# A change to a kernel

A Trainium2 kernel in raw Bass. Each change is traced through the code before it is run; then its result is given, and at the end why.

## The inputs

From the reference program:

~~~python
D_MODEL = 1024
BATCH = 1
SEQ = 256
DEPTH = 2
GRID_W = 64
CTX_LEN = 256
HEAD_DIM = 64
ATTN_HEADS = 8
KV_HEADS = 2
Q_PER_KV = ATTN_HEADS // KV_HEADS
ATTN_WIDTH = ATTN_HEADS * HEAD_DIM
KV_WIDTH = KV_HEADS * HEAD_DIM
WINDOW = 128
BLOCK = 128
FOURIER_GROUPS = 4
FOURIER_GROUP_DIM = 64
FOURIER_WIDTH = FOURIER_GROUPS * FOURIER_GROUP_DIM
CONV_GROUPS = 4
CONV_WIDTH = 256
CONV_TAPS = 3
MIX_WIDTH = ATTN_WIDTH + FOURIER_WIDTH + CONV_WIDTH
PROJ_SIZES = (ATTN_WIDTH, KV_WIDTH, KV_WIDTH, ATTN_WIDTH,
              FOURIER_WIDTH, FOURIER_WIDTH,
              CONV_WIDTH, CONV_WIDTH, CONV_WIDTH, CONV_WIDTH)
PROJ_WIDTH = 2 * ATTN_WIDTH + 2 * KV_WIDTH + 2 * FOURIER_WIDTH + 4 * CONV_WIDTH
ROPE_FREQS = HEAD_DIM // 4
ROPE_BASE = 10000.0
NORM_EPS = 1e-6
N_EVEN = (DEPTH + 1) // 2
N_ODD = DEPTH // 2
N_MOD = 9
D_FF = 2816
EPS = 1e-6
DA_HEADS = 4
DA_HD = 64
DA_VD = 2 * DA_HD
ML_HEADS = 4
ML_QK = 64
ML_V = 128
ML_CONV = 3
GLA_HEADS = 4
GLA_K = 128
CHUNK = 64
def setup_inputs(seed=0):
    out = dict(first_inputs(seed))
    for name, value in second_inputs(seed + 1).items():
        if name != "x":
            out[name + "_2"] = value
    return out
def setup_inputs(seed=0):
    import zlib
    import numpy as np
    out = dict(_drawn_inputs(seed))
    spreads = {}
    factors = {'b_mod': 3.092,
     'sink': 21.561,
     'conv_b': 8.0,
     'mlstm_conv_b_2': 3.831,
     'mlstm_norm_g_2': 3.322}
    for name, (base, spread) in spreads.items():
        noise = np.random.default_rng([zlib.crc32(name.encode()), seed]).standard_normal(out[name].shape)
        drawn = base * np.exp(spread * noise) if base else spread * noise
        out[name] = jnp.asarray(drawn.astype(out[name].dtype))
    for name, factor in factors.items():
        out[name] = (out[name] * factor).astype(out[name].dtype)
    return out
~~~

## The kernel

This version passes the check below. Parts that the changes do not touch are left out, as marked.

~~~python
import math
from contextlib import ExitStack
import numpy as np
import concourse.bass as bass
from concourse import mybir
F32 = mybir.dt.float32
U32 = mybir.dt.uint32
F32R = mybir.dt.float32r
ALU = mybir.AluOpType
ACT = mybir.ActivationFunctionType
AX = mybir.AxisListType
P = 128
D = 1024
KC = D // P
SEQ = 256
CTX = 256
NT = SEQ + CTX
TT = NT // P
DEPTH = 2
EPS = 1e-6
BANK = 512
HD = 64
HEADS = 8
# ... lines 24 to 29 left out
DA_HEADS = 4
ML_HEADS = 4
GLA_HEADS = 4
CHUNK = 64
LAM_INIT = 0.8 - 0.6 * math.exp(-0.3 * 0)
GLA_TAU = 16.0
STAGE = 2
RING = 4
DEEP = 4
LEAD = 2
FH = FC // 2
SEG = 256
# ... lines 42 to 51 left out
        axis, half, f = (p % 64) // 32, (p % 32) // 16, p % 16
# ... lines 53 to 92 left out
        self.kind, self.rises, self.kw, self.start = kind, rises, kw, {}
    def at(self, name, k=0):
        return self.start.get(name, 0) + k
# ... lines 96 to 106 left out
def plan():
# ... lines 108 to 114 stand in the diff
        if hper:
            host = dict(queue[0])
            segs = hper * (n // 4)
            queue[0]["seg0"] += segs
            if queue[0]["seg0"] == queue[0]["segs"]:
# ... lines 120 to 126 stand in the diff
    def norm(mode, nt, n=0, **kw):
        r = {"ms_sum": 1, "rms_ready": 1, "diag_ready": 1, "rstd_ready": 1}
        if mode == "pre":
            r.update({"t_ready": KC, "hi_ready": KC, "h_ready": KC})
# ... lines 131 to 141 stand in the diff
        queue[0]["seg0"] += segs
        add("mod", {"mod_rows": segs, "mod_cols": segs, "mod_sum0": segs // 2, "mod_sum1": segs // 2,
                    "mod_kept": segs}, host=None, n=segs, **m)
    def modvec(block, l, parts=(0,)):
# ... lines 146 to 149 left out
    for l in range(DEPTH):
        both = l < DEPTH - 1
        nt = NT if both else SEQ
# ... lines 153 to 169 left out
        na, sets = 8 * tiles, tiles // 2
# ... lines 171 to 179 stand in the diff
        if both:
# ... lines 181 to 183 left out
    for l in range(DEPTH):
        last = l == DEPTH - 1
# ... lines 186 to 199 left out
        if l == 0:
            gemm(w, 0, 8, "copy", dst=0)
# ... lines 202 to 227 stand in the diff
    add("store", {"out_T": 4, "out_sb": 4})
# ... lines 229 to 234 left out
def build_program(nc, t, const, out):
    phases, total = plan()
    seen = {}
    with ExitStack() as stack:
# ... lines 239 to 245 stand in the diff
            base_of[name] = end
            end += 4 * n
        sb("stretch", [P, sum(sizes.values())])
        def over(name, base, at, shape, dt=F32):
            return nc.alloc_sbuf_tensor_at(name, shape, dt, offset=base_of[base] + 4 * at)
        resid = over("resid", "resid", 0, [P, KC, NT])
        big = over("big", "big", 0, [P, 24 * NT])
        big3 = big[:, :].rearrange("p (c n) -> p c n", n=NT)
        vtok = over("vtok", "vtok", 0, [P, TT, D])
        vda = over("vda", "vtok", 0, [P, TT, 4, P])
        vm = over("vm", "vtok", TT * 4 * P, [P, TT, 4, P + 1])
        hT = over("hT", "hT", 0, [P, KC, NT])
        mixT = over("mixT", "mixT", 0, [P, KC, NT])
        stage = over("stage", "stage", 0, [P, STAGE, KC, P])
# ... lines 260 to 265 stand in the diff
        g_lo = over("g_lo", "big", 12 * NT, [P, 12, NT], F32R)
        w_hi = over("w_hi", "scr", 0, [P, RING, KC, P], F32R)
# ... lines 268 to 271 left out
        rows1 = sb("rows1", [120, P])
# ... lines 273 to 279 stand in the diff
        epsc = sb("epsc", [P, 1])
# ... lines 281 to 284 left out
        gt = work[:, 3584:4096]
# ... lines 286 to 292 stand in the diff
        small = sb("small", [P, 256])
        wgate = sb("wgate", [P, KC, P])
        gateb = sb("gateb", [64, 2])
        wlr = sb("wlr", [P, KC, 64])
        wgla = sb("wgla", [64, GLA_HEADS * P])
        sems = {}
        def S(name):
            if name not in sems:
                sems[name] = stack.enter_context(nc.semaphore(name))
            return sems[name]
        def up(ins, name, times=1, by=1):
            seen[name] = seen.get(name, 0) + times * by
            return ins.then_inc(S(name), by)
# ... lines 306 to 314 left out
        ident = C("ident")
# ... lines 316 to 321 left out
        onesPP = ones[:, 0:P]
        xstage = vtok[:, :, :]
        G_PRE, G_POST, NORM_G, FINAL_G = 32, 48, 64, 112
        CONV_W, CONV_B, MCONV_W, MCONV_B, DIFF_G, ML_G, GLA_G, GLA_B = 0, 12, 16, 28, 32, 33, 37, 39
# ... lines 326 to 332 left out
        def evacuated(eng, p):
            for b in range(8):
                if p.at(f"bank_free{b}"):
                    eng.wait_ge(S(f"bank_free{b}"), p.at(f"bank_free{b}"))
            for name in ("mod_sum0", "mod_sum1", "mod_kept"):
                if p.at(name):
                    eng.wait_ge(S(name), p.at(name))
        def turns(eng, n, step, peel=False):
# ... lines 341 to 464 left out
        mm, tr = nc.tensor.matmul, nc.tensor.transpose
# ... lines 466 to 525 left out
        W_X = (("hi", "hi"), ("hi", "lo"), ("lo", "hi"))
        def pe_gemm(eng, p):
            k = p.kw
            a, b = k["tok"]
            ks, u0, per, step, evac = k["ks"], p.at("unit_done"), k["per"], k["step"], k["evac"]
            w_part = {"hi": w_hi, "lo": w_lo}
            x_part = {"hi": h_hi, "lo": h_lo} if k["src"] == "h" else {"hi": g_hi, "lo": g_lo}
# ... lines 533 to 544 stand in the diff
                    u = u0 + j * per + s
# ... lines 546 to 566 stand in the diff
# ... lines 567 to 634 left out
        def act_norm(eng, p):
# ... lines 636 to 640 left out
            if mode == "pre":
                m = 2 * p.kw["block"] + p.kw["l"]
                for c in range(KC):
                    eng.wait_ge(S("t_ready"), p.at("t_ready", c + 1))
                    for v in range(nt // SEQ):
                        sh = modT[m][:, p.kw["n"] * 24 + c, v:v + 1]
                        cols = slice(v * SEQ, (v + 1) * SEQ)
                        last = act(h_hi[:, c, cols], tnorm[:, c % 3, cols], ACT.Identity, bias=sh, scale=1.0)
                    up(last, "hi_ready")
        def act_split(eng, u, i=0, turn=0, rounds=1):
            slot, full, arrived, _ = arrival(u, i, turn)
            eng.wait_ge(full, arrived)
            if u >= RING:
# ... lines 654 to 666 stand in the diff
            n = b - a
            u0, per, step, evac = p.at("unit_done"), k["per"], k["step"], k["evac"]
            turn = per * step
            for i, js, rounds in turns(eng, k["n"], step, peel=k["peel"]):
                for j in js:
# ... lines 672 to 676 left out
                    if evac == "swiglu" and j % 2 == 0:
                        eng.wait_ge(S("unit_done"), i * turn + (u0 + j + 1))
# ... lines 679 to 704 left out
        V = nc.vector
        def link(ins):
            chain["dve"] += 1
            ins.then_inc(S("dve_chain"), 1)
            nc.vector.wait_ge(S("dve_chain"), chain["dve"])
# ... lines 710 to 806 left out
        def dve_split(eng, u, i=0, turn=0, rounds=1):
            eng.wait_ge(S("w_hi"), i * turn + (u + 1))
            up(V.tensor_tensor(w_lo[:, u % RING], arrival(u)[0], w_hi[:, u % RING].bitcast(F32), ALU.subtract), "w_ready", rounds)
# ... lines 810 to 820 stand in the diff
            n = b - a
            u0, per, step, evac = p.at("unit_done"), k["per"], k["step"], k["evac"]
            turn = per * step
            def evacuate(i, j, rounds):
                if evac in ("copy", "swiglu") and not k["sumsq"] and (j % 2) != (evac == "swiglu"):
                    return
                eng.wait_ge(S("unit_done"), i * turn + (u0 + j * per + per))
# ... lines 828 to 888 left out
        G = nc.gpsimd
        def plink(ins):
            chain["pool"] += 1
            ins.then_inc(S("pool_chain"), 1)
            G.wait_ge(S("pool_chain"), chain["pool"])
        def conv3(x, y, taps, w, bias, sets, done=None):
# ... lines 895 to 897 left out
            plink(G.tensor_scalar(tap2, x, w[2], None, ALU.mult))
# ... lines 899 to 910 stand in the diff
            return [(t_, h, 0 if t_ < 2 else SEQ, 4 if t_ < 2 else 2) for t_ in range(TT if p.kw["both"] else 2) for h in range(HEADS)]
        def pe_mix1(eng, p):
            l, sets = p.kw["l"], 2 if p.kw["both"] else 1
            items = items1(p)
            evacuated(eng, p)
# ... lines 916 to 956 left out
            def values(n):
# ... lines 958 to 960 left out
                if h == 0:
                    if t_ < 2:
                        eng.wait_ge(S("dft3_gated"), p.at("dft3_gated", 2))
                    else:
                        eng.wait_ge(S("att_kept"), p.at("att_kept", t_ - 1))
# ... lines 966 to 979 left out
            eng.wait_ge(S("att_kept"), p.at("att_kept", N // HEADS))
            for c in range(4):
                for t_ in range(N // HEADS):
                    last = tr(ps[:, c, t_ * P:t_ * P + P], atok1[:, t_, c * P:c * P + P], ident)
                up(last, "att_T")
        def act_mix1(eng, p):
            l, sets = p.kw["l"], 2 if p.kw["both"] else 1
# ... lines 987 to 1000 left out
            def exps(n):
# ... lines 1002 to 1008 left out
                if h == HEADS - 1:
                    eng.wait_ge(S("sink_args"), p.at("sink_args", t_ + 1))
# ... lines 1011 to 1018 left out
            for n in range(len(items)):
# ... lines 1020 to 1026 stand in the diff
            link(V.stream_shuffle(tmp, x, SWAP16))
# ... lines 1028 to 1030 left out
        def dve_mix1(eng, p):
# ... lines 1032 to 1042 left out
                up(V.tensor_tensor(mixT[:, 4 + c, 0:nt], ps[:, 6 + c, 0:nt], big3[:, 12 + c, 0:nt], ALU.mult), "dft3_gated")
# ... lines 1044 to 1053 left out
            def keep(t_):
                heads = slice(t_ * HEADS, (t_ + 1) * HEADS)
                eng.wait_ge(S("sink_exp"), p.at("sink_exp", t_ + 1))
                link(V.tensor_tensor(rsum[:, heads], rsum[:, heads], esink[:, heads], ALU.add))
                link(V.reciprocal(rsum[:, heads], rsum[:, heads]))
                eng.wait_ge(S("pv_done"), p.at("pv_done", HEADS * (t_ + 1)))
                up(V.tensor_tensor(atok1[:, t_, :].rearrange("p (h e) -> p h e", e=HD), ps[:, 6 + t_ % 2, :].rearrange("p (h e) -> p h e", e=HD),
# ... lines 1061 to 1072 stand in the diff
            evacuated(eng, p)
# ... lines 1074 to 1081 left out
            up(G.tensor_tensor(mixT[:, 6:8, 0:nt], hT[:, 6:8, 0:nt], big3[:, 20:22, 0:nt], ALU.mult), "conv_done")
# ... lines 1083 to 1090 stand in the diff
        mtok = big3[:, 0:4, :].rearrange("p t (h e) -> p t h e", h=4)
        grow = [hT[0:64, i, :] for i in range(4)]
        acol, ecol = hT[:, 5, 0:256], hT[:, 6, 0:256]
        ssq = small[:, 168:200]
        dcol = small[:, 200:204]
        items2 = [(h, qt) for h in range(DA_HEADS) for qt in range(TT)]
# ... lines 1097 to 1108 stand in the diff
                k0, kt = keys2(qt)
# ... lines 1110 to 1200 left out
            for h in range(ML_HEADS):
                eng.wait_ge(S("mem_normed"), p.at("mem_normed", h + 1))
                for tile in range(TT):
                    last = tr(ps[:, 4 + h, tile * P:tile * P + P], mtok[:, tile, h, :], ident)
                up(last, "mem_T")
        def act_even(eng, p):
            evacuated(eng, p)
            eng.wait_ge(S("lam_e"), p.at("lam_e", 1))
            up(act(small[:, 162:164], small[:, 160:162], ACT.Exp), "lam_ready")
# ... lines 1210 to 1254 left out
            def square_mem(h):
                eng.wait_ge(S("mem_done"), p.at("mem_done", 2 * h + 2))
                for tile in range(TT):
# ... lines 1258 to 1260 left out
                    act(junk, mtok[:, tile, h, :], ACT.Square, accum_out=ssq[:, 16 + 4 * tile + h:17 + 4 * tile + h]).then_inc(S("act_chain"), 1)
            for j in range(8):
# ... lines 1263 to 1269 left out
                for a in range(2):
                    act(decay[:, j % 2, a, 0, :], dargs[:, j % 2, a, 0, :], ACT.Exp, bias=a_of(a))
# ... lines 1272 to 1277 stand in the diff
            square_mem(3)
            eng.wait_ge(S("act_chain"), chain["act"])
# ... lines 1280 to 1286 stand in the diff
            eng.wait_ge(S("gate_rows"), p.at("gate_rows", 1))
# ... lines 1288 to 1382 left out
            args(0)
# ... lines 1384 to 1389 stand in the diff
                    memory(j - 1)
# ... lines 1391 to 1394 left out
            rs = ssq[:, 16:32].rearrange("p (t h) -> p t h", h=4)
# ... lines 1396 to 1406 stand in the diff
            eng.wait_ge(S("gate_rows"), p.at("gate_rows", 1))
# ... lines 1408 to 1412 left out
            rs = ssq[:, 0:16].rearrange("p (t h) -> p t h", h=4)
            up(G.tensor_tensor(atok, atok, rs.unsqueeze(3).broadcast_to([P, TT, 4, P]), ALU.mult), "att_normed")
        lrT = scr[0:64, 0:512]
# ... lines 1416 to 1430 stand in the diff
                    eng.wait_ge(S("z_sb"), p.at("z_sb", i - 3))
# ... lines 1432 to 1434 left out
            for i, (d, h) in enumerate(STREAMS):
                eng.wait_ge(S("ckd"), p.at("ckd", i + 1))
                if i >= 4:
                    eng.wait_ge(S("ckd_sb"), p.at("ckd_sb", i - 3))
# ... lines 1439 to 1441 left out
            for i, (d, h) in enumerate(STREAMS):
                eng.wait_ge(S("ckd_sb"), p.at("ckd_sb", i + 1))
# ... lines 1444 to 1448 left out
            for i, (d, h) in enumerate(STREAMS):
                eng.wait_ge(S("x_in"), p.at("x_in", i + 1))
                eng.wait_ge(S("xkd_sb"), p.at("xkd_sb", i - 3)) if i >= 4 else eng.wait_ge(S("ckd_sb"), p.at("ckd_sb", 8))
# ... lines 1452 to 1454 left out
                eng.wait_ge(S("a_sb"), p.at("a_sb", i - 3)) if i >= 4 else eng.wait_ge(S("st_sb"), p.at("st_sb", 8))
# ... lines 1456 to 1458 left out
                up(last, "a_done")
# ... lines 1460 to 1495 stand in the diff
                alink(act(e, z, ACT.Abs))
                alink(act(e, e, ACT.Exp, scale=-1.0))
                up(act(e, e, ACT.Ln, bias=1.0), "la_ln")
            for i in range(8):
                eng.wait_ge(S("cums"), p.at("cums", i + 1))
                up(act(ckd[:, i, :], big3[:, 16 + i, SEQ:NT], ACT.Exp, bias=bend[:, i:i + 1], scale=-1.0 / GLA_TAU), "c_exp")
            for i in range(8):
                eng.wait_ge(S("ckd_T"), p.at("ckd_T", i + 1))
                up(act(ckdT[:, i, :], ps[:, i % 4, 0:SEQ], ACT.Copy), "ckd_sb")
            for i in range(8):
# ... lines 1506 to 1524 stand in the diff
                eng.wait_ge(S("z_done"), p.at("z_done", i + 1))
                up(V.tensor_scalar(big3[:, 16 + i, :], ps[:, 1 + i % 4, :], cols2[:, GLA_B + i:GLA_B + i + 1], None, ALU.add), "z_sb")
            for d in range(2):
# ... lines 1528 to 1530 left out
                for h in range(GLA_HEADS):
                    i = 4 * d + h
                    back = slice(None, None, -1) if d else slice(None)
                    bc, bx = big3[:, 16 + i, SEQ:NT], big3[:, 16 + i, 0:SEQ]
                    V.tensor_tensor_scan(bc[:, back], ones[:, 0:SEQ], bc[:, back], 0.0, ALU.mult, ALU.add)
                    link(V.tensor_tensor_scan(bx[:, back], restart[:, d, :][:, back], bx[:, back], 0.0, ALU.mult, ALU.add))
# ... lines 1537 to 1550 stand in the diff
                V.tensor_tensor(mixT[:, i, SEQ:NT], big3[:, 4 + h, 0:SEQ], mixT[:, i, SEQ:NT], ALU.mult)
                up(V.tensor_tensor(hT[:, i, 0:SEQ], big3[:, 4 + h, 0:SEQ], hT[:, i, 0:SEQ], ALU.mult), "x_in")
            for i, (d, h) in enumerate(STREAMS):
                eng.wait_ge(S("a_done"), p.at("a_done", i + 1))
# ... lines 1555 to 1590 stand in the diff
        @block.tensor
        def _(eng):
            run(eng, {"setup": pe_setup, "constants": pe_constants, "load": pe_load, "mod": pe_mod, "norm": pe_norm, "gemm": pe_gemm,
# ... lines 1594 to 1604 stand in the diff
# ... lines 1605 to 1645 left out
~~~

## The check

Each version is built for the chip and then run in the instruction-level simulator with its race detector on. The run must end, and the outputs must be finite and agree with the reference within bounds. A version can fail by a data race, a semaphore race, a deadlock, NaN or inf, wrong values, a read of memory that it has not written, or a refusal by the build. The simulator fills memory that was never written with NaN and refuses most reads of bytes that still belong to an earlier tile.

## Change 1, to the kernel above

~~~diff
--- before.py
+++ after.py
@@ -108,7 +108,7 @@
     ph = []
     def add(kind, rises, **kw):
         ph.append(Phase(kind, rises, **kw))
-    def gemm(w, col0, n, evac, tok=(0, NT), src="h", ks=(KC,), row0=0, fed=True, peel=False, sumsq=None, hper=0, **kw):
+    def gemm(w, col0, n, evac, tok=(0, NT), src="h", ks=(KC,), row0=0, fed=True, peel=False, sumsq=None, hper=0, order=tuple(range(KC)), **kw):
         per = 2 if evac == "tok" else len(ks)
         r = gemm_rises(n, per, evac, fed, sumsq)
         host = None
@@ -120,7 +120,7 @@
                 queue.pop(0)
             assert not queue or queue[0]["seg0"] < queue[0]["segs"]
             r.update({"mod_rows": segs, "mod_cols": segs, "mod_sum0": segs // 2, "mod_sum1": segs // 2, "mod_kept": segs})
-        add("gemm", r, hper=hper, host=host, w=w, col0=col0, n=n, evac=evac, tok=tok, src=src, ks=ks,
+        add("gemm", r, hper=hper, host=host, order=order, w=w, col0=col0, n=n, evac=evac, tok=tok, src=src, ks=ks,
             per=per, step=2 if evac == "tok" else 4, row0=row0, fed=fed, peel=peel or not fed, sumsq=sumsq, **kw)
     def squares(nt, after):
         add("squares", {"sq_ready": KC, "sq_used": KC, "sums_clear": 1}, nt=nt, after=after)
@@ -131,11 +131,9 @@
         else:
             r["normed"] = KC * (nt // SEQ)
         add("norm", r, mode=mode, nt=nt, n=n, **kw)
-    def feed(after=()):
-        add("feed", {"w_hi": LEAD, "w_ready": LEAD}, after=after)
-    def mixsplit(nt, *after):
-        feed(after)
-        add("mixsplit", {"hi_ready": KC, "h_ready": KC}, nt=nt)
+    def feed():
+        add("feed", {"w_hi": LEAD, "w_ready": LEAD})
+    out_rises = {"hi_ready": KC, "h_ready": KC, "w_hi": LEAD, "w_ready": LEAD}
     queue = [dict(block=b, l=l, seg0=0, segs=(3, 9)[b] * D // SEG) for b in range(2) for l in range(DEPTH)]
     def mod(segs):
         m = dict(queue[0])
@@ -171,9 +169,8 @@
         add("mix1", {"v_T": 1, "v_sb": 1, "k_swapped": 1, "roped": 1, "gates_done": 1, "scores_ready": na, "negmax_ready": na,
                      "probs_raw": na, "probsT_done": na, "probsT_sb": na, "pv_done": na, "sink_args": tiles, "sink_exp": tiles,
                      "att_kept": tiles, "att_T": 4, "att_gated": 4, "dft1": 2 * sets, "dft1_sb": 2 * sets, "dft2": 2, "dft2_sb": 2,
-                     "dft3": 2, "dft3_gated": 2, "conv_done": 1}, l=l, both=both)
-        mixsplit(nt, "att_gated", "conv_done")
-        gemm(("w_out", l), 0, 8, "copy", tok=(0, nt), dst=0, sumsq="big", hper=2)
+                     "dft3": 2, "dft3_gated": 2, "conv_done": 1, **out_rises}, l=l, both=both)
+        gemm(("w_out", l), 0, 8, "copy", tok=(0, nt), dst=0, sumsq="big", hper=2, order=(4, 5, 6, 7, 0, 1, 2, 3))
         if both:
             modvec(0, l, (1,))
         norm("post", nt, block=0, l=l)
@@ -202,26 +199,26 @@
             gemm(w, 1024, 2, "tok", dst="vda")
             gemm(w, 1536, 4, "copy", dst=8)
             gemm(w, 2048, 2, "tok", dst="vm")
+            add("presplit", {"small_hi": 1, "small_lo": 1}, l=l)
             gemm(w, 2560, 4, "copy", dst=12, fed=False)
             add("even", {"gate_rows": 1, "gate_bias": 1, "gate_ln": 1, "rows_ready": 1, "lam_e": 1, "lam_ready": 1, "roped2": 1,
                          "scores_ready": 32, "negmax_ready": 16, "probs_raw": 32, "probs_ready": 16, "probsT_done": 16, "probsT_sb": 16,
                          "pv_done": 16, "att_evac": 16, "att_sq": 16, "conv_lin": 1, "conv_silu": 1, "ones_set": 1,
                          "acol_T": 1, "acol_sb": 1, "ecol_sb": 1, "bcast": 8, "args": 8, "decay": 8, "qk_done": 4, "weighted": 8,
                          "numden": 8, "mem_done": 8, "roots": 2, "rstds": 2, "att_normed": 1, "mem_normed": 4,
-                         "att_T": 4, "mem_T": 4, "osig": 1, "mix_done": 8}, l=l)
-            mixsplit(NT, "mix_done")
+                         "att_T": 4, "mem_T": 4, "osig": 1, "mem_gated": 4, **out_rises}, l=l)
             gemm(("even_w_out_2", 0), 0, 8, "resid", l=l, g=1, sumsq="resid")
         else:
             gemm(w, 0, 4, "copy", tok=(0, SEQ), dst=0)
             gemm(w, 512, 4, "copy", dst=4)
             gemm(w, 1024, 4, "tok", dst="vtok")
+            add("presplit", {"small_hi": 1, "small_lo": 1}, l=l)
             gemm(w, 2048, 8, "copy", tok=(0, SEQ), dst=8, fed=False)
             add("odd", {"lr_done": 1, "lr_sb": 1, "z_done": 8, "z_sb": 8, "la_ln": 2, "cums": 8,
-                        "c_exp": 8, "ckd": 8, "ckd_T": 8, "ckd_sb": 8, "st_done": 8, "st_sb": 8,
-                        "x_exp": 8, "x_in": 8, "xkd_T": 8, "xkd_sb": 8, "a_done": 8, "a_sb": 8,
-                        "u_done": 24, "u_sb": 24, "o_done": 1, "o_sb": 4, "r_silu": 1, "hsq": 4, "hsum": 4, "hms": 4, "hrms": 4,
-                        "mix_done": 4}, l=l)
-            mixsplit(SEQ, "mix_done")
+                        "c_exp": 8, "ckd": 8, "ckd_T": 8, "ckd_sb": 8, "st_done": 8, "st_sb": 8, "masked": 1,
+                        "x_exp": 8, "e_exp": 1, "x_in": 8, "xkd_T": 8, "xkd_sb": 8, "a_done": 8, "a_sb": 8,
+                        "u_done": 24, "u_sb": 24, "o_done": 4, "r_silu": 1, "o_sq": 8, "o_roots": 1, "o_normed": 4, "o_T": 8,
+                        "o_gated": 8, **out_rises}, l=l)
             gemm(("odd_w_out_2", 0), 0, 8, "resid", tok=(0, SEQ), l=l, g=1, sumsq="resid")
         ffn(1, SEQ if last else NT, (0, 0, 0, 0) if last else (2, 4, 2, 4))
     norm("final", SEQ)
@@ -239,7 +236,8 @@
         def sb(name, shape, dt=F32):
             return stack.enter_context(nc.sbuf_tensor(name, shape, dt))
         sizes = {"resid": KC * NT, "big": 24 * NT, "hT": KC * NT, "mixT": KC * NT, "vtok": TT * D + TT * ML_HEADS, "stage": STAGE * KC * P,
-                 "scr": 2 * RING * KC * P, "modw": 2 * KC * SEG}
+                 "scr": 2 * RING * KC * P, "modw": 2 * KC * SEG,
+                 "wfbd": 4 * P, "svec": 2 * KC * 32}
         base_of = {}
         end = -(-nc.sbuf_base // 32) * 32
         for name, n in sizes.items():
@@ -260,6 +258,8 @@
         scr = over("scr", "scr", 0, [P, 2 * RING * KC * P])
         modw = over("modw", "modw", 0, [P, 2, KC, SEG])
         deep = over("deep", "modw", 0, [P, DEEP, KC, P])
+        wgate_p = [over(f"wgate_{n}", "big", (20 + 2 * i) * NT, [P, KC, P], F32R) for i, n in enumerate(("hi", "lo"))]
+        wlr_p = [over(f"wlr_{n}", at, 0, [P, KC, 64], F32R) for n, at in (("hi", "wfbd"), ("lo", "svec"))]
         h_hi = over("h_hi", "hT", 0, [P, KC, NT], F32R)
         h_lo = over("h_lo", "mixT", 0, [P, KC, NT], F32R)
         g_hi = over("g_hi", "big", 0, [P, 12, NT], F32R)
@@ -273,7 +273,7 @@
         rows2 = sb("rows2", [47, P])
         cols1 = sb("cols1", [P, 120])
         cols2 = sb("cols2", [P, 47])
-        svec = sb("svec", [P, 2, KC, 32])
+        svec = over("svec", "svec", 0, [P, 2, KC, 32])
         modT = [sb(f"modT{i}", [P, 24 if i < 2 else 72, 2]) for i in range(4)]
         modA = [sb(f"modA{i}", [P, 2 if i < 2 else 6, KC, 2]) for i in range(4)]
         ps = stack.enter_context(nc.psum_tensor("ps", [P, 8, BANK], F32))
@@ -286,7 +286,7 @@
         tnorm = work[:, 2560:4096].rearrange("p (s n) -> p s n", n=NT)
         rstd = ps[:, 7, :]
         ones = sb("ones", [P, SEQ])
-        wfbd = sb("wfbd", [P, 4, P])
+        wfbd = over("wfbd", "wfbd", 0, [P, 4, P])
         sinkb = sb("sinkb", [P, DEPTH * HEADS])
         nsink = sb("nsink", [P, DEPTH * HEADS])
         dlam = sb("dlam", [P, 4 * HD])
@@ -533,12 +533,13 @@
             x_ready, x_chunks = ("h_ready", KC) if k["src"] == "h" else ("g_ready", FH)
             def weights(i, u):
                 eng.wait_ge(S("w_ready"), i * (step * per) + (u + 1))
-            def operand(x):
-                eng.wait_ge(S(x_ready), p.at(x_ready) - x_chunks + x + 1)
-            def chunk(j, u, c, x):
+            order = k["order"]
+            def operand(n):
+                eng.wait_ge(S(x_ready), p.at(x_ready) - x_chunks + n + 1)
+            def chunk(j, u, c, x, first, final):
                 for wp, xp in W_X:
                     last = mm(ps[:, j, 0:b - a], w_part[wp][:, u % RING, c, :], x_part[xp][:, x, a:b],
-                              start=x == 0 and wp == xp, stop=x == sum(ks) - 1 and wp == "lo")
+                              start=first and wp == xp, stop=final and wp == "lo")
                 return last
             def product(i, j, rounds):
                 for s, kc in enumerate(ks):
@@ -546,21 +547,22 @@
                     weights(i, u)
                     if s == 0:
                         eng.wait_ge(S(f"bank_free{j}"), p.at(f"bank_free{j}") + i)
-                    for c in range(kc):
+                    for n in range(kc):
+                        c = order[n] if per == 1 else n
                         x = sum(ks[:s]) + c
                         if j == 0:
-                            operand(x)
-                        last = chunk(j, u, c, x)
+                            operand(sum(ks[:s]) + n)
+                        last = chunk(j, u, c, x, s + n == 0, s == per - 1 and n == kc - 1)
                     up(last, "unit_done", rounds)
             def product_pair(i, rounds):
                 for j in range(2):
                     weights(i, u0 + j)
                     eng.wait_ge(S(f"bank_free{j}"), p.at(f"bank_free{j}") + i)
-                for x in range(KC):
-                    operand(x)
+                for n, x in enumerate(order):
+                    operand(n)
                     for j in range(2):
-                        last = chunk(j, u0 + j, x, x)
-                        if x == KC - 1:
+                        last = chunk(j, u0 + j, x, x, n == 0, n == KC - 1)
+                        if n == KC - 1:
                             up(last, "unit_done", rounds)
             def token_pair(i, j, rounds):
                 u = u0 + 2 * j
@@ -654,13 +656,16 @@
                 eng.wait_ge(S("unit_done"), i * turn + (u - RING + 1))
             up(act(w_hi[:, u % RING], slot, ACT.Copy), "w_hi", rounds)
         def act_feed(eng, p):
-            for name in p.kw["after"]:
-                eng.wait_ge(S(name), p.at(name))
             for s in range(LEAD):
                 act_split(eng, p.at("unit_done") + s)
-        def act_mixsplit(eng, p):
-            for c in range(KC):
-                up(act(h_hi[:, c, 0:p.kw["nt"]], mixT[:, c, 0:p.kw["nt"]], ACT.Copy), "hi_ready")
+        def act_high(p, c, x, nt, **kw):
+            up(act(h_hi[:, c, 0:nt], x, ACT.Copy, **kw), "hi_ready")
+        def act_presplit(eng, p):
+            if p.kw["l"]:
+                eng.wait_ge(S("mod_rows"), p.at("mod_rows"))
+            w, parts = (wlr, wlr_p) if p.kw["l"] else (wgate, wgate_p)
+            eng.wait_ge(S("unit_done"), p.at("unit_done"))
+            up(act(parts[0][:, :, :], w[:, :, :], ACT.Copy), "small_hi")
         def act_gemm(eng, p):
             k = p.kw
             a, b = k["tok"]
@@ -810,11 +815,13 @@
         def dve_feed(eng, p):
             for s in range(LEAD):
                 dve_split(eng, p.at("unit_done") + s)
-        def dve_mixsplit(eng, p):
-            for c in range(KC):
-                eng.wait_ge(S("hi_ready"), p.at("hi_ready", c + 1))
-                x = mixT[:, c, 0:p.kw["nt"]]
-                up(V.tensor_tensor(h_lo[:, c, 0:p.kw["nt"]], x, h_hi[:, c, 0:p.kw["nt"]].bitcast(F32), ALU.subtract), "h_ready")
+        def dve_low(eng, p, n, c, nt):
+            eng.wait_ge(S("hi_ready"), p.at("hi_ready", n + 1))
+            up(V.tensor_tensor(h_lo[:, c, 0:nt], mixT[:, c, 0:nt], h_hi[:, c, 0:nt].bitcast(F32), ALU.subtract), "h_ready")
+        def dve_presplit(eng, p):
+            w, parts = (wlr, wlr_p) if p.kw["l"] else (wgate, wgate_p)
+            eng.wait_ge(S("small_hi"), p.at("small_hi", 1))
+            up(V.tensor_tensor(parts[1][:, :, :], w[:, :, :], parts[0][:, :, :].bitcast(F32), ALU.subtract), "small_lo")
         def dve_gemm(eng, p):
             k = p.kw
             a, b = k["tok"]
@@ -899,12 +906,11 @@
             plink(G.tensor_tensor(y[:, :, 1:SEQ], y[:, :, 1:SEQ], tap0[:, :, 0:SEQ - 1], ALU.add))
             ins = G.tensor_tensor(y[:, :, 0:SEQ - 1], y[:, :, 0:SEQ - 1], tap2[:, :, 1:SEQ], ALU.add)
             up(ins, done) if done else plink(ins)
-        probs = scr[:, 0:2048].rearrange("p (s k) -> p s k", k=512)
-        probsT = scr[:, 2048:3072].rearrange("p (s b q) -> p s b q", s=2, b=4)
+        probs = vtok[:, :, P:P + 512]
+        probsT = vtok[:, :, P + 512:P + 512 + 2 * P].rearrange("p b (s q) -> p s b q", s=2)
         dftU = scr[:, 4096:6144].rearrange("p (g k) -> p g k", k=512)
         dftF = scr[:, 6144:7168].rearrange("p (c n) -> p c n", n=NT)
-        kswap = scr[:, 7168:7680]
-        tapped = scr[:, 7680:8192]
+        kswap, tapped = big3[:, 22, :], big3[:, 23, :]
         atok1 = hT[:, 0:4, :]
         nmx, nm, rsum, esink = (small[:, 32 * i:32 * i + 32] for i in range(4))
         def items1(p):
@@ -1020,7 +1026,18 @@
                 exps(n)
                 if n:
                     keep_T(n - 1)
+                if n == HEADS - 1:
+                    eng.wait_ge(S("dft3_gated"), p.at("dft3_gated", 2))
+                    act_feed(eng, p)
+                if n == HEADS + 3:
+                    eng.wait_ge(S("conv_done"), p.at("conv_done", 1))
+                    for c in range(4, KC):
+                        act_high(p, c, mixT[:, c, 0:nt], nt)
             keep_T(len(items) - 1)
+            eng.wait_ge(S("att_T"), p.at("att_T", 4))
+            for c in range(4):
+                eng.wait_ge(S("att_gated"), p.at("att_gated", c + 1))
+                act_high(p, c, mixT[:, c, 0:nt], nt)
         def rotary(chunks, n, tmp, name):
             shape = [P, n, SEQ]
             x, tmp = chunks[:, :, 0:SEQ], tmp.rearrange("p (c n) -> p c n", n=SEQ)
@@ -1061,12 +1078,20 @@
                                    rsum[:, heads].unsqueeze(2).broadcast_to([P, HEADS, HD]), ALU.mult), "att_kept")
             for n in range(len(items)):
                 maxima(n)
+                if n == HEADS + 2:
+                    dve_feed(eng, p)
+                if n == HEADS + 5:
+                    for c in range(4, KC):
+                        dve_low(eng, p, c - 4, c, nt)
                 if n >= HEADS and n % HEADS == 4:
                     keep(n // HEADS - 1)
             keep(len(items) // HEADS - 1)
             for c in range(4):
                 eng.wait_ge(S("att_T"), p.at("att_T", c + 1))
                 up(V.tensor_tensor(mixT[:, c, 0:nt], ps[:, c, 0:nt], big3[:, 6 + c, 0:nt], ALU.mult), "att_gated")
+                if c:
+                    dve_low(eng, p, 3 + c, c - 1, nt)
+            dve_low(eng, p, 7, 3, nt)
         def pool_mix1(eng, p):
             l, sets = p.kw["l"], 2 if p.kw["both"] else 1
             nt = sets * SEQ
@@ -1083,8 +1108,8 @@
         probs2 = scr[:, 0:3072].rearrange("p (s k) -> p s k", k=512)
         wT = scr[:, 3072:4096].rearrange("p (s k) -> p s k", k=512)
         rot = scr[:, 4096:6144]
-        junk = scr[:, 4096:4224]
-        decay = scr[:, 4224:7296].rearrange("p (s t r q) -> p s t r q", s=2, t=2, r=3)
+        junk = hT[:, 7, 0:P]
+        decay = big[:, 4 * NT:10 * NT].rearrange("p (s t r q) -> p s t r q", s=2, t=2, r=3)
         dargs = mixT[:, 0:4, :].rearrange("p (s t) (r q) -> p s t r q", s=2, r=2)
         convt = mixT[:, 6:8, :]
         atok = big3[:, 20:24, :].rearrange("p t (h e) -> p t h e", h=4)
@@ -1097,12 +1122,17 @@
         N2 = len(items2)
         def keys2(qt):
             return (0, 4) if qt < 2 else (SEQ, 2)
+        def narrow(eng, p, out, parts):
+            eng.wait_ge(S("small_lo"), p.at("small_lo"))
+            x = {"hi": h_hi, "lo": h_lo}
+            w = {"hi": parts[0], "lo": parts[1]}
+            for k in range(KC):
+                for wp, xp in W_X:
+                    last = mm(out, w[wp][:, k, :], x[xp][:, k, :], start=k == 0 and wp == xp, stop=k == KC - 1 and wp == "lo")
+            return last
         def pe_even(eng, p):
             evacuated(eng, p)
-            for k in range(KC):
-                for part in (h_hi, h_lo):
-                    last = mm(ps[:, 6, :], wgate[:, k, :], part[:, k, :].bitcast(F32), start=k == 0 and part is h_hi, stop=k == KC - 1 and part is h_lo)
-            up(last, "gate_rows")
+            up(narrow(eng, p, ps[:, 6, :], wgate_p), "gate_rows")
             eng.wait_ge(S("roped2"), p.at("roped2", 1))
             def scores(i):
                 h, qt = items2[i]
@@ -1272,6 +1302,8 @@
                     act(decay[:, j % 2, a, 1, :], ps[:, 3 + j % 2, 0:SEQ], ACT.Exp, bias=a_of(2 + a), scale=-1.0)
                     last = act(decay[:, j % 2, a, 2, :], dargs[:, j % 2, a, 1, :], ACT.Exp, bias=a_of(2 + a))
                 up(last, "decay")
+                if j == 1:
+                    act_feed(eng, p)
                 if j in (3, 5, 7):
                     square_mem((j - 3) // 2)
             up(act(big3[:, 12:16, :], big3[:, 12:16, :], ACT.Sigmoid), "osig")
@@ -1280,7 +1312,10 @@
             roots(1)
             for h in range(DA_HEADS):
                 eng.wait_ge(S("att_T"), p.at("att_T", h + 1))
-                up(act(mixT[:, h, :], ps[:, h, :], ACT.Copy, scale=small[:, 165:166]), "mix_done")
+                act_high(p, h, ps[:, h, :], NT, scale=small[:, 165:166])
+            for h in range(ML_HEADS):
+                eng.wait_ge(S("mem_gated"), p.at("mem_gated", h + 1))
+                act_high(p, 4 + h, mixT[:, 4 + h, :], NT)
         def dve_even(eng, p):
             evacuated(eng, p)
             rotary(big3[:, 0:8], 8, rot, "roped2")
@@ -1384,6 +1419,8 @@
             args(1)
             for j in range(8):
                 weighted(j)
+                if j == 2:
+                    dve_feed(eng, p)
                 if j + 2 < 8:
                     args(j + 2)
                 if j:
@@ -1396,11 +1433,17 @@
             for h in range(ML_HEADS):
                 m = mtok[:, :, h, :]
                 up(V.tensor_tensor(m, m, rs[:, :, h].unsqueeze(2).broadcast_to([P, TT, P]), ALU.mult), "mem_normed")
+            for h in range(DA_HEADS):
+                eng.wait_ge(S("hi_ready"), p.at("hi_ready", h + 1))
+                up(V.scalar_tensor_tensor(h_lo[:, h, :], ps[:, h, :], small[:, 165:166], h_hi[:, h, :].bitcast(F32), ALU.mult, ALU.subtract), "h_ready")
             eng.wait_ge(S("osig"), p.at("osig", 1))
             for h in range(ML_HEADS):
                 eng.wait_ge(S("mem_T"), p.at("mem_T", h + 1))
                 up(V.scalar_tensor_tensor(mixT[:, 4 + h, :], ps[:, 4 + h, :], cols2[:, ML_G + h:ML_G + h + 1], big3[:, 12 + h, :], ALU.mult, ALU.mult),
-                   "mix_done")
+                   "mem_gated")
+                if h:
+                    dve_low(eng, p, 3 + h, 3 + h, NT)
+            dve_low(eng, p, 7, 7, NT)
         def pool_even(eng, p):
             evacuated(eng, p)
             up(G.memset(vm[:, :, :, P:P + 1], 1.0), "ones_set")
@@ -1416,15 +1459,14 @@
         ckd = scr[:, 512:2560].rearrange("p (i n) -> p i n", n=SEQ)
         ckdT = scr[:, 2560:4608].rearrange("p (i n) -> p i n", n=SEQ)
         state = scr[:, 4608:6656].rearrange("p (i n) -> p i n", n=SEQ)
-        amask = scr[:, 0:2048].rearrange("p (i n) -> p i n", n=SEQ)
+        amask = big3[:, 8:16, SEQ:NT]
+        otok = big[:, 16 * NT:20 * NT].rearrange("p (a h e) -> p a h e", a=2, h=GLA_HEADS)
+        ojunk = big[:, 20 * NT:20 * NT + SEQ]
         bend, blast, eblast = small[:, 0:8], small[:, 32:64], small[:, 64:96]
         STREAMS = [(d, h) for d in range(2) for h in range(GLA_HEADS)]
         def pe_odd(eng, p):
             evacuated(eng, p)
-            for k in range(KC):
-                for part in (h_hi, h_lo):
-                    last = mm(ps[0:64, 0, :], wlr[:, k, :], part[:, k, :].bitcast(F32), start=k == 0 and part is h_hi, stop=k == KC - 1 and part is h_lo)
-            up(last, "lr_done")
+            up(narrow(eng, p, ps[0:64, 0, :], wlr_p), "lr_done")
             eng.wait_ge(S("lr_sb"), p.at("lr_sb", 1))
             for i, (d, h) in enumerate(STREAMS):
                 if i >= 4:
@@ -1460,36 +1502,34 @@
             eng.wait_ge(S("xkd_sb"), p.at("xkd_sb", 8))
             eng.wait_ge(S("a_sb"), p.at("a_sb", 8))
             for i, (d, h) in enumerate(STREAMS):
-                for half in range(2):
-                    for a in range(2):
-                        mm(ps[:, h, half * SEQ + a * P:half * SEQ + a * P + P], vtok[:, a, h * SEQ + half * P:h * SEQ + half * P + P],
-                           amask[:, i, a * P:a * P + P], start=d + half + a == 0, stop=False, skip_group_check=True)
+                for a in range(2):
+                    mm(ps[:, h, a * SEQ:a * SEQ + SEQ], amask[:, i, a * P:a * P + P], vtok[:, a, h * SEQ:h * SEQ + SEQ],
+                       start=d + a == 0, stop=False, skip_group_check=True)
             for st in range(4):
                 for i, (d, h) in enumerate(STREAMS):
                     c = 3 - st if d else st
                     r, a, n = slice(64 * (c % 2), 64 * (c % 2) + 64), c // 2, 8 * st + i
                     if st:
                         eng.wait_ge(S("u_sb"), p.at("u_sb", n - 7))
-                    for half in range(2):
-                        last = mm(ps[:, h, half * SEQ + c * CHUNK:half * SEQ + c * CHUNK + CHUNK], state[:, i, half * P:half * P + P],
-                                  mixT[:, i, c * CHUNK:c * CHUNK + CHUNK], start=False, stop=True, skip_group_check=True)
+                    last = mm(ps[r, h, a * SEQ:a * SEQ + SEQ], mixT[:, i, c * CHUNK:c * CHUNK + CHUNK], state[:, i, :],
+                              start=False, stop=True, skip_group_check=True)
                     if st < 3:
                         if n >= 4:
                             eng.wait_ge(S("u_sb"), p.at("u_sb", n - 3))
                         up(mm(ps[:, 4 + n % 4, 0:SEQ], hT[r, i, SEQ + a * P:SEQ + a * P + P], vtok[r, a, h * SEQ:h * SEQ + SEQ],
                               start=True, stop=True), "u_done")
-            up(last, "o_done")
+                    elif d:
+                        up(last, "o_done")
             for h in range(GLA_HEADS):
-                eng.wait_ge(S("hsq"), p.at("hsq", h + 1))
+                eng.wait_ge(S("o_normed"), p.at("o_normed", h + 1 if h < 2 else 4))
                 for half in range(2):
-                    last = mm(ps[:, 4 + h, 0:SEQ], onesPP, hT[:, h, half * SEQ:half * SEQ + SEQ], start=half == 0, stop=half == 1)
-                up(last, "hsum")
-            eng.wait_ge(S("mix_done"), p.at("mix_done", 4))
+                    for a in range(2):
+                        last = tr(ps[:, (4 + 2 * h + half) % 8, a * P:a * P + P], otok[:, a, h, half * P:half * P + P], ident)
+                    up(last, "o_T")
         def act_odd(eng, p):
             evacuated(eng, p)
             eng.wait_ge(S("lr_done"), p.at("lr_done", 1))
             up(act(lrT, ps[0:64, 0, :], ACT.Copy), "lr_sb")
-            up(act(big3[:, 8:16, 0:SEQ], big3[:, 8:16, 0:SEQ], ACT.Silu), "r_silu")
             for d in range(2):
                 eng.wait_ge(S("z_sb"), p.at("z_sb", 4 * d + 4))
                 z, e = big3[:, 16 + 4 * d:20 + 4 * d, :], hT[:, 4 * d:4 * d + 4, :]
@@ -1506,19 +1546,25 @@
                 b = big3[:, 16 + i, 0:SEQ]
                 act(mixT[:, i, 0:SEQ], b, ACT.Exp, scale=1.0 / GLA_TAU)
                 act(mixT[:, i, SEQ:NT], b, ACT.Exp, scale=-1.0 / GLA_TAU)
-                for c in range(4):
-                    cols = slice(c * CHUNK, (c + 1) * CHUNK)
-                    act(hT[:, i, cols], b[:, cols], ACT.Exp, bias=blast[:, 4 * i + c:4 * i + c + 1], scale=-1.0 / GLA_TAU)
-                up(act(eblast[:, 4 * i:4 * i + 4], blast[:, 4 * i:4 * i + 4], ACT.Exp), "x_exp")
+                up(act(hT[:, i, 0:SEQ], hT[:, i, 0:SEQ], ACT.Exp), "x_exp")
+            up(act(eblast, blast, ACT.Exp), "e_exp")
             for i in range(8):
                 eng.wait_ge(S("xkd_T"), p.at("xkd_T", i + 1))
                 up(act(hT[:, i, SEQ:NT], ps[:, i % 4, 0:SEQ], ACT.Copy), "xkd_sb")
+            up(act(big3[:, 8:16, 0:SEQ], big3[:, 8:16, 0:SEQ], ACT.Silu), "r_silu")
             for h in range(GLA_HEADS):
-                eng.wait_ge(S("o_sb"), p.at("o_sb", h + 1))
-                up(act(hT[:, h, :], big3[:, 4 + h, :], ACT.Square), "hsq")
-            for h in range(GLA_HEADS):
-                eng.wait_ge(S("hms"), p.at("hms", h + 1))
-                up(act(hT[:, 4 + h, 0:SEQ], hT[:, 4 + h, 0:SEQ], ACT.Sqrt), "hrms")
+                eng.wait_ge(S("o_done"), p.at("o_done", h + 1))
+                for a in range(2):
+                    n = 2 * h + a
+                    if n:
+                        eng.wait_ge(S("o_sq"), p.at("o_sq", n))
+                    up(act(ojunk, ps[:, h, a * SEQ:a * SEQ + SEQ], ACT.Square, accum_out=ssq[:, n:n + 1]), "o_sq")
+            eng.wait_ge(S("o_sq"), p.at("o_sq", 8))
+            up(act(ssq[:, 0:8], ssq[:, 0:8], ACT.Sqrt, scale=1.0 / (2 * P), bias=epsc[:, :]), "o_roots")
+            act_feed(eng, p)
+            for c in range(KC):
+                eng.wait_ge(S("o_gated"), p.at("o_gated", c + 1))
+                act_high(p, c, mixT[:, c, 0:SEQ], SEQ)
         def dve_odd(eng, p):
             evacuated(eng, p)
             for i in range(8):
@@ -1537,14 +1583,17 @@
                     end = bc[:, 0:1] if d else bc[:, SEQ - 1:SEQ]
                     ends = bx.rearrange("p (c k) -> p c k", k=CHUNK)[:, :, 0 if d else CHUNK - 1]
                     V.tensor_scalar(blast[:, 4 * i:4 * i + 4], ends, 1.0 / GLA_TAU, None, ALU.mult)
-                    up(V.tensor_scalar(bend[:, i:i + 1], end, 1.0 / GLA_TAU, None, ALU.mult), "cums")
+                    link(V.tensor_scalar(bend[:, i:i + 1], end, 1.0 / GLA_TAU, None, ALU.mult))
+                    up(V.scalar_tensor_tensor(hT[:, i, 0:SEQ].rearrange("p (c k) -> p c k", k=CHUNK), bx.rearrange("p (c k) -> p c k", k=CHUNK),
+                                              -1.0 / GLA_TAU, blast[:, 4 * i:4 * i + 4].unsqueeze(2).broadcast_to([P, 4, CHUNK]),
+                                              ALU.mult, ALU.add), "cums")
             for i, (d, h) in enumerate(STREAMS):
                 eng.wait_ge(S("c_exp"), p.at("c_exp", i + 1))
                 up(V.tensor_tensor(ckd[:, i, :], ckd[:, i, :], big3[:, 4 + h, SEQ:NT], ALU.mult), "ckd")
             for i in range(8):
                 eng.wait_ge(S("st_done"), p.at("st_done", i + 1))
                 up(V.tensor_copy(state[:, i, :], ps[:, 4 + i % 4, 0:SEQ]), "st_sb")
-            link(V.memset(amask[:, :, :], 0.0))
+            eng.wait_ge(S("masked"), p.at("masked", 1))
             for i, (d, h) in enumerate(STREAMS):
                 eng.wait_ge(S("x_exp"), p.at("x_exp", i + 1))
                 V.scalar_tensor_tensor(mixT[:, i, 0:SEQ], big3[:, h, 0:SEQ], P ** -0.5, mixT[:, i, 0:SEQ], ALU.mult, ALU.mult)
@@ -1555,36 +1604,37 @@
                 up(V.copy_predicated(amask[:, i, :].rearrange("p (a q) -> p a q", a=2),
                                      gmask[:, d, :].bitcast(U32).unsqueeze(1).broadcast_to([P, 2, P]),
                                      ps[:, 4 + i % 4, 0:SEQ].rearrange("p (a q) -> p a q", a=2)), "a_sb")
+            eng.wait_ge(S("e_exp"), p.at("e_exp", 1))
             for st in range(3):
                 for i, (d, h) in enumerate(STREAMS):
                     c, n = 3 - st if d else st, 8 * st + i
                     eng.wait_ge(S("u_done"), p.at("u_done", n + 1))
                     up(V.scalar_tensor_tensor(state[:, i, :], state[:, i, :], eblast[:, 4 * i + c:4 * i + c + 1], ps[:, 4 + n % 4, 0:SEQ],
                                               ALU.mult, ALU.add), "u_sb")
-            eng.wait_ge(S("o_done"), p.at("o_done", 1))
+            eng.wait_ge(S("o_roots"), p.at("o_roots", 1))
+            link(V.reciprocal(ssq[:, 0:8], ssq[:, 0:8]))
             for h in range(GLA_HEADS):
-                up(V.tensor_copy(big3[:, 4 + h, :], ps[:, h, :]), "o_sb")
-            for h in range(GLA_HEADS):
-                eng.wait_ge(S("hsum"), p.at("hsum", h + 1))
-                up(V.tensor_scalar(hT[:, 4 + h, 0:SEQ], ps[:, 4 + h, 0:SEQ], 1.0 / (2 * P), EPS, ALU.mult, ALU.add), "hms")
+                up(V.tensor_tensor(otok[:, :, h, :], ps[:, h, :].rearrange("p (a e) -> p a e", a=2),
+                                   ssq[:, 2 * h:2 * h + 2].unsqueeze(2).broadcast_to([P, 2, SEQ]), ALU.mult), "o_normed")
+            dve_feed(eng, p)
             eng.wait_ge(S("r_silu"), p.at("r_silu", 1))
-            for h in range(GLA_HEADS):
-                eng.wait_ge(S("hrms"), p.at("hrms", h + 1))
-                rs = hT[:, 4 + h, 0:SEQ]
-                link(V.reciprocal(rs, rs))
-                for half in range(2):
-                    o = mixT[:, 2 * h + half, 0:SEQ]
-                    link(V.scalar_tensor_tensor(o, big3[:, 4 + h, half * SEQ:half * SEQ + SEQ], cols2[:, GLA_G + half:GLA_G + half + 1], rs,
-                                                ALU.mult, ALU.mult))
-                    last = V.tensor_tensor(o, o, big3[:, 8 + 2 * h + half, 0:SEQ], ALU.mult)
-                up(last, "mix_done")
+            for c in range(KC):
+                eng.wait_ge(S("o_T"), p.at("o_T", c + 1))
+                up(V.scalar_tensor_tensor(mixT[:, c, 0:SEQ], ps[:, (4 + c) % 8, 0:SEQ], cols2[:, GLA_G + c % 2:GLA_G + c % 2 + 1],
+                                          big3[:, 8 + c, 0:SEQ], ALU.mult, ALU.mult), "o_gated")
+                if c:
+                    dve_low(eng, p, c - 1, c - 1, SEQ)
+            dve_low(eng, p, KC - 1, KC - 1, SEQ)
+        def pool_odd(eng, p):
+            evacuated(eng, p)
+            up(G.memset(amask, 0.0), "masked")
         def run(eng, stages):
             for p in phases:
                 if p.kind in stages:
                     stages[p.kind](eng, p)
         @block.gpsimd
         def _(eng):
-            run(eng, {"squares": pool_squares, "gemm": pool_gemm, "mix1": pool_mix1, "even": pool_even})
+            run(eng, {"squares": pool_squares, "gemm": pool_gemm, "mix1": pool_mix1, "even": pool_even, "odd": pool_odd})
         @block.sync
         def _(eng):
             run(eng, {"setup": sp_setup, "fetch": sp_fetch, "mod": sp_mod, "gemm": sp_gemm, "store": sp_store})
@@ -1594,11 +1644,11 @@
                       "mix1": pe_mix1, "even": pe_even, "odd": pe_odd, "store": pe_store})
         @block.scalar
         def _(eng):
-            run(eng, {"setup": act_setup, "load": act_load, "squares": act_squares, "feed": act_feed, "mixsplit": act_mixsplit, "norm": act_norm, "gemm": act_gemm,
+            run(eng, {"setup": act_setup, "load": act_load, "squares": act_squares, "feed": act_feed, "presplit": act_presplit, "norm": act_norm, "gemm": act_gemm,
                       "mix1": act_mix1, "even": act_even, "odd": act_odd, "store": act_store})
         @block.vector
         def _(eng):
-            run(eng, {"setup": dve_setup, "constants": dve_constants, "load": dve_load, "feed": dve_feed, "mixsplit": dve_mixsplit, "mod": dve_mod, "modvec": dve_modvec, "norm": dve_norm,
+            run(eng, {"setup": dve_setup, "constants": dve_constants, "load": dve_load, "feed": dve_feed, "presplit": dve_presplit, "mod": dve_mod, "modvec": dve_modvec, "norm": dve_norm,
                       "gemm": dve_gemm, "mix1": dve_mix1, "even": dve_even, "odd": dve_odd, "store": dve_store})
     for name, n in total.items():
         assert seen.get(name, 0) == n, (name, seen.get(name, 0), n)
~~~

### Trace

1. Hunks in order.
- `gemm` gains `order`; `feed` loses `after`; the `mixsplit` phase goes and its rises move into mix1, even and odd as `out_rises`.
- mix1's `w_out` gemm takes order (4,5,6,7,0,1,2,3). even and odd get a `presplit` before their last gemm of `w`, and new semaphore counts.
- `wfbd` and `svec` become named regions. `wgate_p` overlays big chunks 20-23; `wlr_p` overlays wfbd and svec.
- `pe_gemm` walks `order`; start and stop become `first` and `final`.
- New `act_high`, `dve_low`, `presplit`. mix1's probs and probsT move to vtok, kswap and tapped to big chunks 22 and 23.
- even: decay to big chunks 4-9, junk to hT chunk 7, `narrow` matmuls, feed inside the loop, split at the end.
- odd: amask to big chunks 8-15 upper half, output token-major in banks 0-3, norm by `accum_out`, transposes to banks 4-7 then 0-3, the final wait on `mix_done` removed, `pool_odd` added.

2. Sizes of the overlays. `wgate_hi` is 8*128 = 1024 words = 2*NT at 20*NT; lo sits at 22*NT and ends at 24*NT, exactly the end of big. `wlr` is 8*64 = 512 words; wfbd has 4*128 = 512, svec 2*8*32 = 512. All fit. The growth of the space is nil, since both regions existed before.

3. Are the `wgate_p` bytes safe from atok, which is big3 20:24? atok is filled from pv results, and PE issues `narrow` before scores and pv. `act_presplit` waits on `unit_done`, so earlier PE reads of g_lo are past. `narrow` waits `small_lo`. Closed. For l=1, svec is read by mod matmuls, and `mod_rows` at its phase value is waited on. Whether later mods remain in the queue rests on left-out lines.

4. `narrow` flags: `start` only at k=0 with ("hi","hi"); `stop` at k=7 with ("lo","hi"), the last of W_X. Operands are F32R on both sides, as in `chunk`. Fine.

5. `pe_gemm` with order. For per=1, kc=8: n=0 takes c=order[0], `first` is s+n==0, `final` is n==7. `operand(n)` waits `p.at(h_ready) - 8 + n + 1`, so it counts arrivals rather than chunk names. mix1 arrivals are chunks 4,5,6,7 then 0..3, from `dve_low(eng, p, c - 4, c, nt)` and `dve_low(eng, p, 3 + c, c - 1, nt)`, last `dve_low(eng, p, 7, 3, nt)`. The names match the order. So data operands are covered; the output banks are the next question.

6. What holds PE back from bank 0 at the start of mix1's `w_out` gemm? pe_mix1 ends with `last = tr(ps[:, c, t_ * P:t_ * P + P], atok1[...], ident)` and `up(last, "att_T")` for c = 0..3, into banks 0-3. The next printed line is `def act_mix1`, so pe_mix1 has no closing wait. DVE then reads those banks: `up(V.tensor_tensor(mixT[:, c, 0:nt], ps[:, c, 0:nt], ...), "att_gated")`.
The gemm's `product(i, j=0)` waits for:
- `w_ready`, raised by `dve_feed` at n == HEADS + 2 = 10, long before;
- `bank_free0` at `p.at(...)`, and mix1's rises contain no `bank_free`, so the value is the one reached before mix1;
- `operand(0)`, h_ready 1 of this phase, raised at n == 13 by `dve_low(eng, p, 0, 4, nt)`, before the last `keep`, hence before the transposes.
All three are met when PE finishes its transposes. `mm(ps[:, 0, 0:b - a], ..., start=True)` can then go out. The product_pair form has the same waits, on banks 0 and 1.

7. Could DVE's read of bank 0 be ordered before that write by something else? DVE waits `att_T` 1 for c=0, then reads. PE's next wait that depends on `att_gated` is `operand(4)`, h_ready 5, from `dve_low(eng, p, 4, 0, nt)`. In n = 0..3 PE has already issued 12 matmuls into bank 0 by then. So the reads of bank 0 for c=0 and the gemm's writes have no edge. Before the change, this gemm's h_ready came only from `mixsplit`, after a feed that waited for `att_gated`; that edge left with `mixsplit`. Per the Trainium skill's PSUM page, engines touching one bank and quadrant must be kept apart by semaphore, and a collision corrupts the reader. The gemm's dispatch loop and its remaining lines are left out; they are not altered by the change.

8. odd, same question. DVE reads `ps[:, (4 + c) % 8, 0:SEQ]`, banks 0-3 for c = 4..7. `h_ready` 1 comes at c=1 by `dve_low(eng, p, 0, 0, SEQ)`, and w_ready earlier by `dve_feed`. PE passes its last transpose after `o_normed` 4 alone, and the removed `eng.wait_ge(S("mix_done"), ...)` is not replaced. So the first gemm matmul overwrites bank 0 while DVE at c=4 still needs it. A second instance.

9. even: DVE's `h_lo` from `ps[:, h, :]` raises h_ready h+1 after its own read of bank h, and ACT's read precedes via hi_ready. Bank 0 is covered with `product`; with `product_pair` bank 1 would be written after h_ready 1, before DVE reads bank 1. The dispatch is not printed.

10. Remaining places. odd's token-major product: amask slice as stationary gives rows q, `start=d + a == 0` clears bank h once, and the state term goes to `ps[r, h, ...]` at partitions 0 or 64, a legal column tile. `o_done` reaches 4 at st=3, i=4..7. The hT exponent argument equals blast - b/16, as before. amask's memset covers columns SEQ:NT only, while Silu works on 0:SEQ. `ojunk` and `otok` lie in chunks 16-20, whose readers have finished at `o_done`. scr is free at each feed as far as printed: `dft3_gated` in mix1, `o_roots` in odd. No deadlock appears: DVE's feed at n=10 needs ACT's feed at n=7, which needs only earlier maxima.

11. Weighing. The arithmetic and counts hold up, but the PSUM banks shared by closing transposes and the following gemm have lost their order. mix1's is met first, in layer 0: PE writes to bank 0 against DVE's `att_gated` read, with no edge on any schedule. A race detector is expected to report that before values are compared.

Verdict before the run: it fails with a data race (chance of passing: 6 in 100).

### Result

The version failed with a data race.

~~~text
PsumBankConflict: PSUM bank conflict (core 0): PE WRITE(ps) and the earlier DVE READ(ps) both use PSUM bank 0, partitions 0-31, and nothing orders them: the earlier instruction is DVE instruction #218 and engine PE is only synchronized with DVE instructions through #217.
Prior Instruction I-13541 : DVE TensorTensor wait:S[att_T]>=1 out=[dt.float32@mixT_55_set:[[4096, 128], [1, 512]]] in=[dt.float32@ps_set:[[4096, 128], [1, 512]], dt.float32@big_50_set+3072:[[12288, 128], [1, 512]]] op=AluOpType.mult  update:S[att_gated]++1
Current Instruction I-3435 :  PE Matmult wait:S[h_ready]>=9 out=[dt.float32@ps_set:[[4096, 128], [1, 512]]] in=[dt.float32r@h_hi_64_set+2048:[[4096, 128], [1, 512]], dt.float32r@w_hi_68_set+2560:[[4096, 128], [1, 128]]] start_tensor_calc=True stop_tensor_calc=False tile_size=(128, 128) tile_position=(0, 0) 
~~~

## Trying a fix

Steps 6 and 7 found it: DVE #218 is the `att_gated` read of bank 0, and I-3435 waits only for `h_ready` 9, the old 8 plus one early arrival. PE needs a closing wait on `att_gated`; steps 8 and 9 name the same slip in odd and, likely through `product_pair`, even.

~~~diff
--- before.py
+++ after.py
@@ -989,4 +989,5 @@
                     last = tr(ps[:, c, t_ * P:t_ * P + P], atok1[:, t_, c * P:c * P + P], ident)
                 up(last, "att_T")
+            eng.wait_ge(S("att_gated"), p.at("att_gated", 4))
         def act_mix1(eng, p):
             l, sets = p.kw["l"], 2 if p.kw["both"] else 1
@@ -1234,4 +1235,5 @@
                     last = tr(ps[:, 4 + h, tile * P:tile * P + P], mtok[:, tile, h, :], ident)
                 up(last, "mem_T")
+            eng.wait_ge(S("h_ready"), p.at("h_ready", 4))
         def act_even(eng, p):
             evacuated(eng, p)
@@ -1527,4 +1529,5 @@
                         last = tr(ps[:, (4 + 2 * h + half) % 8, a * P:a * P + P], otok[:, a, h, half * P:half * P + P], ident)
                     up(last, "o_T")
+            eng.wait_ge(S("o_gated"), p.at("o_gated", 8))
         def act_odd(eng, p):
             evacuated(eng, p)
~~~

Each wait stands after the last transpose of its phase, so every DVE read of the transposed banks that it counts precedes the next gemm. The counted increments need only transposes already issued and work of ACT and DVE, so no cycle arises, and no rise changes. The remaining risk is a second fault that this one hid: the scr slots fed inside even's loop, or svec under `wlr_p` while mods still run, both resting on left-out lines. Chance of passing: 77 in 100.

The patched version passed the check.

The run confirms that `att_gated` 4 orders mix1's reads before the `w_out` gemm; the patched version was not run on a chip. The odd and even waits were not tested alone. The order exceeds the need: for mix1, odd and even in turn, counts 2, 6 and 2 would cover banks 0 and 1, and in the forms printed the gemm writes banks 2 and 3 only after it has waited for all eight operands. "need only transposes already issued and work of ACT and DVE" is false for odd: `dve_feed` also needs the weights' arrival.

## Why change 1 failed

The deciding rule is the message's, and the Trainium skill's PSUM page states it too: engines sharing a bank and quadrant need a semaphore. An early operand's `h_ready` says nothing about a later read of the output bank.

Before the change, `mixsplit(nt, "att_gated", "conv_done")` held ACT's feed and all splits behind `att_gated`, so `w_ready` and `h_ready` followed DVE's reads.

A chip can be harmed, depending on timing: the matmul may overwrite unread data, and an overlap raises a collision error and can corrupt what the reader gets.

The trace in hindsight. Steps 6 and 7 decided it: bank 0, `h_ready` raised at n = 13, `operand(4)` as the first wait behind `att_gated`, and 4*3 = 12 matmuls before it. All recount correctly.

Step 10 is false in "which needs only earlier maxima": ACT's feed also waits for `dft3_gated` 2 and for the weights' arrival. DVE's `dft3_gated` line stands before its maxima loop, so no cycle follows.

The patched version closes step 8's second fault by the wait for `o_gated` 8 and step 9's exposure by the wait for `h_ready` 4. Neither fault was run alone. Step 9's dispatch, step 3's mod queue and step 10's free `scr` rest on left-out lines.

To carry over. When a matmul chain is made to start on early-arriving operands, list the PSUM banks it writes, and check that each earlier access by another engine to the same bank and quadrant is ordered, by a wait, before the chain's first write there.
